# A change to a kernel

A Trainium2 kernel in Tile. Each change is traced through the code before it is run; then its result is given, and at the end why.

## The inputs

From the reference program:

~~~python
D_MODEL = 1024
BATCH = 1
SEQ = 512
DEPTH = 1
DEC_BATCH = 1
DEC_SEQ = 256
PAST_LEN = 128
DA_HEADS = 4
DA_HEAD_DIM = 64
DA_V_DIM = 2 * DA_HEAD_DIM
DA_WIDTH = DA_HEADS * DA_V_DIM
Q_BLOCK = 128
T5_BUCKETS = 32
T5_MAX_DIST = 128
GRID_W = 64
NA_HEADS = 8
NA_HEAD_DIM = 64
NA_WIDTH = NA_HEADS * NA_HEAD_DIM
NA_ROWS_MAX = 8
NA_COLS = 16
SPLIT_SIZES = (
    DA_HEADS * 2 * DA_HEAD_DIM,
    DA_HEADS * 2 * DA_HEAD_DIM,
    DA_WIDTH,
    DA_WIDTH,
    NA_WIDTH,
    NA_WIDTH,
    NA_WIDTH,
    NA_WIDTH,
    2 * D_MODEL,
)
IN_WIDTH = 4 * DA_WIDTH + 4 * NA_WIDTH + 2 * D_MODEL
NORM_EPS = 1e-6
SUBLN_EPS = 1e-5
kernel_name = "gated_diffattn_natten_encoder"
_drawn_inputs = setup_inputs
def setup_inputs(seed: int = 0) -> dict:
    key = jax.random.key(seed)
    ks = jax.random.split(key, 15)
    def nrm(k, shape, scale):
        return jax.random.normal(k, shape, jnp.float32) * scale
    return {
        "x_prompt": nrm(ks[0], (BATCH, SEQ, D_MODEL), 1.0),
        "x_sample": nrm(ks[1], (DEC_BATCH, DEC_SEQ, D_MODEL), 1.0),
        "t5_rel_bias": nrm(ks[2], (T5_BUCKETS, DA_HEADS), 0.5),
        "pre_norm_w": 1.0 + nrm(ks[3], (DEPTH, D_MODEL), 0.05),
        "post_norm_w": 1.0 + nrm(ks[4], (DEPTH, D_MODEL), 0.05),
        "w_in": nrm(ks[5], (DEPTH, D_MODEL, IN_WIDTH), D_MODEL ** -0.5),
        "lambda_q1": nrm(ks[6], (DEPTH, DA_HEAD_DIM), 0.1),
        "lambda_k1": nrm(ks[7], (DEPTH, DA_HEAD_DIM), 0.1),
        "lambda_q2": nrm(ks[8], (DEPTH, DA_HEAD_DIM), 0.1),
        "lambda_k2": nrm(ks[9], (DEPTH, DA_HEAD_DIM), 0.1),
        "subln_w": 1.0 + nrm(ks[10], (DEPTH, DA_V_DIM), 0.05),
        "na_rpb": nrm(ks[11], (DEPTH, NA_HEADS, 2 * NA_ROWS_MAX - 1, 2 * NA_COLS - 1), 0.5),
        "w_o_diff": nrm(ks[12], (DEPTH, DA_WIDTH, D_MODEL), DA_WIDTH ** -0.5),
        "w_o_na": nrm(ks[13], (DEPTH, NA_WIDTH, D_MODEL), NA_WIDTH ** -0.5),
        "w_out": nrm(ks[14], (DEPTH, D_MODEL, D_MODEL), D_MODEL ** -0.5),
    }
def setup_inputs(seed=0):
    import zlib
    import numpy as np
    out = dict(_drawn_inputs(seed))
    spreads = {}
    factors = {'lambda_q1': 3.009, 'lambda_k2': 8.0}
    for name, (base, spread) in spreads.items():
        noise = np.random.default_rng([zlib.crc32(name.encode()), seed]).standard_normal(out[name].shape)
        drawn = base * np.exp(spread * noise) if base else spread * noise
        out[name] = jnp.asarray(drawn.astype(out[name].dtype))
    for name, factor in factors.items():
        out[name] = (out[name] * factor).astype(out[name].dtype)
    return out
~~~

## The kernel

This version passes the check below.

~~~python
from contextlib import ExitStack
import numpy as np
import concourse.bass as bass
import concourse.tile as tile
from concourse import mybir
from concourse.bass_utils import run_bass_kernel_spmd
from concourse.masks import make_identity
F32 = mybir.dt.float32
F32R = mybir.dt.float32r
BF16 = mybir.dt.bfloat16
AF = mybir.ActivationFunctionType
ALU = mybir.AluOpType
P = 128
D = 1024
KT = 8
NP, NS = 512, 256
NT = NP + NS
TT = NT // P
HN = NT // 2
MASKED = -1.0e30
WARM = 9
LAT = dict(st=6.5, tv=2.0, vo=7.0, ss=2.0, s2=4.0, ks=9.0)
def _bucket(rel):
    n = abs(rel)
    b = n if n < 8 else 8 + sum(n >= s for s in (12, 16, 23, 32, 46, 64, 91))
    return b + (16 if rel > 0 else 0)
def _bias_tables(t5, rpb):
    def grid(shape):
        return [a.reshape(-1) for a in np.indices(shape)]
    a = []
    for rows, far in ((8, 48), (4, 32)):
        cq, rq = (x[:, None] for x in grid((P // rows, rows)))
        j, rk = grid((64 + far, rows))
        rel = (rk - rq) * 64 + j - far - cq
        a.append(np.moveaxis(t5[np.vectorize(_bucket)(rel)], -1, 0))
    b = np.full((8, P, 4, 256), MASKED, np.float32)
    def put(kind, own, dr, dc):
        for h in range(8):
            b[h, :, kind][own] = rpb[h][dr[own] + 7, dc[own] + 15]
    def wide(q, k):
        return np.broadcast_arrays(*[x[:, None] for x in q], *[x[None, :] for x in k])
    ci, rq, cj, rk = wide(grid((16, 8)), grid((32, 8)))
    put(0, (cj >= ci) & (cj < ci + 16), rk - rq, cj - ci - 8)
    e, ci, rq, f, cj, rk = wide(grid((2, 8, 8)), grid((2, 16, 8)))
    put(1, e == f, rk - rq, cj + 48 * f - ci - 56 * e)
    for t in range(2):
        ci, rq, cj, rk = wide(grid((32, 4)), grid((64, 4)))
        ci = ci + 32 * t
        start = np.clip(ci - 8, 0, 48)
        put(2 + t, (cj >= start) & (cj < start + 16), rk - rq, cj - ci)
    b = b.reshape(4, 2, P, 4, 256).transpose(0, 2, 3, 1, 4)
    return np.concatenate(a, axis=2), b.reshape(4, P, 2048)
def _ap(t, off, dims):
    return bass.AP(tensor=t.tensor, offset=t.offset + off, ap=[t.ap[0]] + dims)
def encoder(ctx, tc, xT, x_p, x_s, wv, wt, wo, wout, pre_w, post_w, subln, biasA, biasB,
            lams, y_p, y_s):
    nc = tc.nc
    strict = [False]
    class Engine:
        def __init__(self, e):
            self.e = e
        def __getattr__(self, name):
            def call(*a, **k):
                x = getattr(self.e, name)(*a, **k)
                return tc.keep_in_program_order(x) if strict[0] else x
            return call
    vec, act, pol = Engine(nc.vector), Engine(nc.scalar), Engine(nc.gpsimd)
    def mm(*a, **k):
        return tc.keep_in_program_order(nc.tensor.matmul(*a, **k))
    def transpose(*a):
        return tc.keep_in_program_order(nc.tensor.transpose(*a))
    def pool(name, stack=ctx, side="left", **kw):
        return stack.enter_context(tc.tile_pool(name=name, side=side, **kw))
    const = pool("const", bufs=1)
    wpool = pool("wpool", bufs=3)
    hT_ctx = ctx.enter_context(ExitStack())
    hpool = pool("hpool", hT_ctx, bufs=1)
    vB_ctx = ctx.enter_context(ExitStack())
    vBpool = pool("vBpool", vB_ctx, bufs=1)
    vA_ctx = ctx.enter_context(ExitStack())
    vApool = pool("vApool", vA_ctx, bufs=1)
    dps = pool("dps", bufs=4, space=bass.MemoryType.PSUM)
    sps = pool("sps", bufs=2, space=bass.MemoryType.PSUM)
    tps = pool("tps", bufs=2, space=bass.MemoryType.PSUM)
    dpool = pool("dram", bufs=1, space=bass.MemoryType.DRAM)
    def dense_tile(nm):
        return dps.tile([P, 512], F32, tag="d", name=nm)
    def sc_tile(nm):
        return sps.tile([P, 512], F32, tag="s", name=nm)
    def tp_tile(nm):
        return tps.tile([P, 512], F32, tag="t", name=nm)
    prew = const.tile([P, KT], F32, name="prew")
    nc.sync.dma_start(prew, pre_w)
    st = ctx.enter_context(ExitStack())
    spool = pool("start", st, side="right", bufs=1)
    warm = spool.tile([P, 512], BF16, name="warm")
    vec.memset(warm, 0.0)
    warm_ps = tp_tile("warm_ps")
    for _ in range(WARM):
        mm(warm_ps, warm[:, 0:P], warm, start=True, stop=True)
    warm_s = const.tile([P, 1], F32, name="warm_s")
    act.copy(warm_s, warm[:, 0:1])
    ident = const.tile([P, P], F32, name="ident")
    make_identity(nc, ident)
    mhalf = const.tile([P, TT], F32, name="mhalf")
    vec.memset(mhalf, -0.5)
    def load_raw(src, nm):
        raw = wpool.tile([P, 512], F32, tag="raw", bufs=6, name=nm)
        nc.sync.dma_start(raw, src)
        return raw
    def split(raw, nm, dst=None, bufs=3):
        hi = (dst or wpool).tile([P, 512], F32R, tag="hi", bufs=bufs, name=nm + "h")
        lo = (dst or wpool).tile([P, 512], F32R, tag="lo", bufs=bufs, name=nm + "l")
        split_to(hi, lo, raw)
        return hi, lo
    def load_w(src, nm, dst=None, bufs=3):
        return split(load_raw(src, nm), nm, dst, bufs)
    def split_to(hi, lo, src):
        act.copy(hi, src)
        vec.tensor_tensor(lo, src, hi.bitcast(F32), ALU.subtract)
    def tok_rows(xp, xs, j):
        if j < 4:
            return bass.AP(tensor=xp.tensor, offset=xp.offset + 16 * j * D,
                           ap=[[D, 16], [64 * D, 8], [1, D]])
        return bass.AP(tensor=xs.tensor, offset=xs.offset + 32 * (j - 4) * D,
                       ap=[[D, 32], [64 * D, 4], [1, D]])
    xk = [spool.tile([P, NT], F32, name=f"x{k}") for k in range(KT)]
    def sp_dma(*a):
        tc.keep_in_program_order(nc.sync.dma_start(*a))
    def start_loads(k):
        first = slice(0, NT if k else NT // 2)
        sp_dma(xk[k][:, first], xT[:, k, first])
        raws[k] = wpool.tile([P, 512], F32, tag="raw", bufs=6, name=f"wv{k}")
        sp_dma(raws[k], wv[k])
        if k == 0:
            sp_dma(xk[k][:, NT // 2:], xT[:, k, NT // 2:])
    raws = {}
    for k in range(4):
        start_loads(k)
    vA = [vApool.tile([P, 512], F32, name=f"vA{j}") for j in range(TT)]
    vB = [vBpool.tile([P, 512], F32, name=f"vB{j}") for j in range(TT)]
    acc = spool.tile([P, NT], F32, name="acc")
    ones = const.tile([P, P], F32, name="ones")
    vec.memset(ones, 1.0)
    rstd = const.tile([P, TT], F32, name="rstd")
    xp_hl = []
    def h_pair(tag, nm, n=NT):
        return (hpool.tile([P, n], F32R, tag="h" + tag, name="h" + nm),
                hpool.tile([P, n], F32R, tag="l" + tag, name="l" + nm))
    def xprep(k):
        hi, lo = h_pair(f"{k}", f"p{k}")
        xp_hl.append((hi, lo))
        n = NT if k else NT // 2
        for f in [slice(a, a + n) for a in range(0, NT, n)]:
            act.activation(hi[:, f], xk[k][:, f], AF.Copy, scale=prew[:, k:k + 1])
            vec.scalar_tensor_tensor(lo[:, f], xk[k][:, f], prew[:, k:k + 1],
                                           hi[:, f].bitcast(F32), ALU.mult, ALU.subtract)
    def v_psum(nm):
        return [dense_tile(f"{nm}d{i}") for i in range(4)] + [sc_tile(f"{nm}s{i}") for i in range(2)]
    def n_mms(out, xh, xl, whi, wlo, first, last, by_part=False):
        terms = ((xh, whi, first, False), (xh, wlo, False, False), (xl, whi, False, last))
        todo = [(j, o, t) for j, o in out for t in range(3)]
        for j, o, t in sorted(todo, key=lambda x: x[2]) if by_part else todo:
            x, w, a, z = terms[t]
            mm(o, x[:, j * P:(j + 1) * P], w, start=a, stop=z)
    def squares(k):
        o = acc if k == 0 else spool.tile([P, NT], F32, tag="sq", bufs=2, name=f"sq{k}")
        act.activation(o, xk[k], AF.Square)
        if k:
            vec.tensor_tensor(acc, acc, o, ALU.add)
    def rstd_rows():
        rp = [tp_tile("rp0"), tp_tile("rp1")]
        for j in range(TT):
            mm(rp[1][:, NS + j:NS + j + 1], acc[:, j * P:(j + 1) * P], ones[:, 0:1],
               start=True, stop=True)
        ms = spool.tile([P, TT], F32, name="ms")
        vec.tensor_scalar(ms, rp[1][:, NS:NS + TT], 1.0 / D, 1e-6, ALU.mult, ALU.add)
        pol.tensor_tensor(rstd, ms, mhalf, ALU.pow)
        diag = spool.tile([P, TT, P], F32, tag="ty", bufs=4, name="diag")
        vec.tensor_tensor(
            diag, _ap(ident, 0, [[0, TT], [1, P]]), _ap(rstd, 0, [[1, TT], [0, P]]), ALU.mult)
        for j in range(TT):
            mm(rp[j // 4][:, (j % 4) * P:(j % 4 + 1) * P], ones, diag[:, j],
               start=True, stop=True)
        vec.tensor_copy(rb[:, 0:NP], rp[0])
        vec.tensor_copy(rb[:, NP:NT], rp[1][:, 0:NS])
    va_ps = v_psum("va")
    rb = spool.tile([P, NT], F32, name="rb")
    xprep(0)
    for k in range(KT):
        w = split(raws[k], f"wv{k}")
        if k + 4 < KT:
            start_loads(k + 4)
        if k == 0:
            squares(0)
        for q in (1, 2) if k == 0 else (k + 2,):
            if q < KT:
                xprep(q)
                squares(q)
        if k == 4:
            sub8 = const.tile([P, 1], F32, name="sub8")
            nc.sync.dma_start(sub8, subln)
            lv = spool.tile([P, 4, 64], F32, name="lv")
            nc.sync.dma_start(lv, bass.AP(tensor=lams.tensor, offset=lams.offset,
                                          ap=[[0, P], [64, 4], [1, 64]]))
        n_mms(list(enumerate(va_ps)), *xp_hl[k], *w, k == 0, k == KT - 1, k < 2)
        if k == 5:
            rstd_rows()
    def v_out(dst, ps):
        for j in range(TT):
            if j % 2:
                vec.tensor_scalar(dst[j], ps[j], rstd[:, j:j + 1], None, ALU.mult)
            else:
                act.activation(dst[j], ps[j], AF.Copy, scale=rstd[:, j:j + 1])
    w = load_w(wv[KT], "wv8")
    v_out(vA, va_ps)
    X, Y, Z = [None] * KT, [None] * 4, [None] * 4
    N1, N2 = slice(0, HN), slice(HN, NT)
    def sub(eng, o, a, b):
        eng.tensor_tensor(o, a, b, ALU.subtract)
    tys = [None] * 4
    def new_split(d, i, nm, src):
        d[i] = h_pair(f"{nm}{i}", f"{nm}{i}_", src.shape[1])
        split_to(*d[i], src)
    def h_diffs(k):
        ha, hb = xk[k], xk[k + 4]
        ty = tys[k] = spool.tile([P, NT], F32, tag="ty", bufs=4, name=f"ty{k}")
        vec.scalar_tensor_tensor(ha, ha, prew[:, k:k + 1], rb, ALU.mult, ALU.mult)
        sub(vec, ty[:, N1], ha[:, N2], ha[:, N1])
        vec.scalar_tensor_tensor(hb, hb, prew[:, k + 4:k + 5], rb, ALU.mult, ALU.mult)
        sub(vec, ty[:, N2], hb[:, N2], ty[:, N1])
        new_split(Y, k, "y", ty)
    def h_first(k):
        X[k] = h_pair(f"{k}", f"{k}_")
        split_to(*[t[:, N1] for t in X[k]], xk[k][:, N1])
    def h_lower(k):
        new_split(X, k + 4, "", xk[k + 4])
    def h_across(k):
        tz = spool.tile([P, HN], F32, tag="tz", bufs=2, name=f"tz{k}")
        sub(vec, tz, xk[k + 4][:, N2], xk[k][:, N2])
        new_split(Z, k, "z", tz)
    def h_last(k):
        t4 = xk[k][:, N2]
        sub(vec, t4, xk[k + 4][:, N1], tys[k][:, N2])
        split_to(*[t[:, N2] for t in X[k]], t4)
    vec.tensor_scalar(sub8, sub8, 0.8, None, ALU.mult)
    vb_ps = [dense_tile("vbd0"), dense_tile("vbd1"), sc_tile("vbs0"), sc_tile("vbs1"),
             tp_tile("vbt0"), tp_tile("vbt1")]
    ks = (0, 4, 1, 5, 2, 6, 3, 7)
    for n, k in enumerate(ks):
        n_mms(list(enumerate(vb_ps)), *xp_hl[k], *w, n == 0, n == KT - 1)
        if n + 1 < KT:
            w = load_w(wv[KT + ks[n + 1]], f"wv{KT + ks[n + 1]}")
        if k < 4:
            h_diffs(k)
        else:
            h_first(k - 4)
    v_out(vB, vb_ps)
    def blocks(X, Y, Z):
        return {
            "B11": lambda k: [t[:, N1] for t in X[k]], "T4": lambda k: [t[:, N2] for t in X[k]],
            "B21": lambda k: [t[:, N1] for t in X[k + 4]],
            "B22": lambda k: [t[:, N2] for t in X[k + 4]],
            "T1": lambda k: [t[:, N1] for t in Y[k]], "T2": lambda k: [t[:, N2] for t in Y[k]],
            "T3": lambda k: Z[k],
        }
    hblk = blocks(X, Y, Z)
    lsum = const.tile([P, 2], F32, name="lsum")
    for i in range(2):
        vec.tensor_tensor(lv[:, 2 * i], lv[:, 2 * i], lv[:, 2 * i + 1], ALU.mult)
        vec.tensor_reduce(lsum[:, i:i + 1], lv[:, 2 * i], mybir.AxisListType.X, ALU.add)
    act.activation(lsum, lsum, AF.Exp)
    nlam = const.tile([P, 1], F32, name="nlam")
    vec.tensor_tensor(nlam, lsum[:, 1:2], lsum[:, 0:1], ALU.subtract)
    vec.tensor_scalar(nlam, nlam, 0.2, None, ALU.subtract)
    zd = [dpool.tile([P, NT], F32, name=f"zd{k}") for k in range(KT)]
    od = [dpool.tile([P, NT], F32, name=f"od{k}") for k in range(KT)]
    gd = [dpool.tile([P, NT], F32, name=f"gd{k}") for k in range(2 * KT)]
    rows_of = (slice(0, 64), slice(64, P))
    def stack_tiles(nm):
        return tuple(stk.tile([P, NT], F32R, tag="stk", name=nm + a) for a in "hl")
    def make_q(ts, src, n):
        hi, lo = ts[0][:, n], ts[1][:, n]
        act.activation(hi, src, AF.Copy, scale=0.125)
        vec.scalar_tensor_tensor(lo, src, 0.125, hi.bitcast(F32), ALU.mult, ALU.subtract)
    def make_k(ts, src, n):
        split_to(ts[0][:, n], ts[1][:, n], src)
    def score_mms(outs, q, k, qsl, ksl):
        for a, b, first, last in ((0, 0, True, False), (0, 1, False, False), (1, 0, False, True)):
            for m, o in enumerate(outs):
                mm(o, qsl(q[a][rows_of[m]]), ksl(k[b][rows_of[m]]), start=first, stop=last)
    def w_blocks(ia, ib, nm):
        a1, a2, b1, b2 = [load_raw(wt[n, :, s * 512:(s + 1) * 512], f"{nm}{n}{s}")
                          for n in (ia, ib) for s in range(2)]
        s1, s2, s4 = [wpool.tile([P, 512], F32, tag="sum", name=f"{nm}s{i}") for i in (1, 2, 4)]
        vec.tensor_tensor(s1, b1, b2, ALU.add)
        vec.tensor_tensor(s2, s1, a1, ALU.subtract)
        vec.tensor_tensor(b1, a1, b1, ALU.subtract)
        vec.tensor_tensor(s4, a2, s2, ALU.subtract)
        return {"A11": a1, "A12": a2, "A22": b2, "S1": s1, "S2": s2, "S3": b1, "S4": s4}
    def product(ps, w, h, first, nm):
        whi, wlo = split(w, nm)
        more = dict(skip_group_check=not first)
        for k in range(4):
            wh, wl = whi[:, k * P:(k + 1) * P], wlo[:, k * P:(k + 1) * P]
            rh, rl = hblk[h](k)
            mm(ps, wh, rh, start=first and k == 0, stop=False, **more)
            mm(ps, wh, rl, start=False, stop=False, **more)
            mm(ps, wl, rh, start=False, stop=k == 3, **more)
            yield 0.49
    held = []
    def pair(ia, ib, nm, use):
        w = w_blocks(ia, ib, nm)
        def bank(i):
            return dense_tile(f"{nm}x{i}")[:, 0:HN]
        def so_far(t, x):
            m = cpool.tile([P, HN], F32, tag=t, name=f"{nm}{t}")
            act.copy(m, x)
            return m
        def add(o, x):
            vec.tensor_tensor(o, o, x, ALU.add)
        x1 = bank(1)
        yield from product(x1, w["A11"], "B11", True, nm + "p1")
        m1 = so_far("m1", x1)
        if held:
            yield from held.pop()()
        x3 = bank(3)
        yield from product(x3, w["S1"], "T1", True, nm + "p5")
        m5 = so_far("m5", x3)
        yield from product(x1, w["S2"], "T2", False, nm + "p6")
        u2 = so_far("u2", x1)
        x2 = bank(2)
        yield from product(x2, w["A12"], "B21", True, nm + "p2")
        add(m1, x2)
        use(0, 0, m1)
        yield from product(x1, w["S3"], "T3", False, nm + "p7")
        add(m5, x1)
        use(1, 1, m5)
        yield from product(x3, w["S4"], "B22", False, nm + "p3")
        add(u2, x3)
        use(0, 1, u2)
        def tail():
            yield from product(x1, w["A22"], "T4", False, nm + "p4")
            yield from use(1, 0, x1) or ()
        held.append(tail)
    halves = (N1, N2)
    def qk_pair(kind, i, ia):
        nm = f"{kind}{i}"
        made = []
        def use(tile_, half, src):
            if not made:
                made.extend(stack_tiles(f"{a}{nm}") for a in "qk")
            qs, ks = made
            (make_k if tile_ else make_q)(ks if tile_ else qs, src, halves[half])
            if (tile_, half) == (1, 0):
                val[kind + "q", i], val[kind + "k", i] = qs, ks
                return [(kind + "k", i)]
        yield from pair(ia, ia + 1, nm, use)
    def spill_pair(ia, ib, da, db, nm):
        gate = nm[0] == "g"
        def use(tile_, half, src):
            t = src
            if (tile_, half) == (1, 0):
                t = cpool.tile([P, HN], F32, tag="c21", bufs=1, name=f"{nm}c21")
            if gate:
                act.activation(t, src, AF.Tanh, scale=0.5)
            elif t is not src:
                act.copy(t, src)
            src = t
            nc.sync.dma_start((db if tile_ else da)[:, halves[half]], src)
        yield from pair(ia, ib, nm, use)
    def bias_table(kind, n):
        src = (biasA if kind == "A" else biasB)[n]
        t = tabpool.tile([P, 2048], F32, tag="tab", name=f"tab{kind}{n}")
        nc.sync.dma_start(t[:, 0:src.shape[1]], src)
        val["tab" + kind, n] = t
    def a_bias(h, gi, i):
        t = val["tabA", h]
        off, rows, far, cols = ((0, 8, 48, 16), (896, 4, 32, 32))[gi]
        a = off + (far - cols * i) * rows
        return t[:, a:a + 64 * rows].rearrange("p (c r) -> p c r", r=rows)
    def a_group(h, t0, nq, rows, gi):
        nk = nq * P
        x = {}
        key = ("A", h, t0)
        def banks(i):
            nm = f"{h}_{t0}_{i}"
            both = [sc_tile(f"sc{nm}{m}") for m in range(2)]
            for n in range(512 // nk):
                f = slice(n * nk, (n + 1) * nk)
                q0 = t0 + (i + n) * P
                x["sc", i + n] = [sc[:, f] for sc in both]
                score_mms(x["sc", i + n], val["Aq", h], val["Ak", h],
                          lambda t: t[:, q0:q0 + P], lambda t: t[:, t0:t0 + nk])
        def scores(i):
            if nk == 512 or i == 0:
                banks(i)
                for n in range(512 // nk):
                    soft(i + n)
                return (512 // nk) * 3.4 * nk / 2400
            return 0.0
        def soft(i):
            nm = f"{h}_{t0}_{i}"
            b = a_bias(h, gi, i)
            if i == 0:
                x["linv"] = small.tile([P, 4, 2], F32, tag="linv", name=f"linv{h}_{t0}")
                x["ss"] = small.tile([P, 4], F32, tag="ss", name=f"ss{h}_{t0}")
            linv = x["linv"]
            pm = []
            st_ = small.tile([P, 4], F32, tag="st", name=f"st{nm}")
            for m, sc in enumerate(x["sc", i]):
                p = ppool.tile([P, 512], F32, tag="p", name=f"p{nm}{m}")
                vec.tensor_tensor_reduce(
                    out=p[:, 0:nk].rearrange("p (c r) -> p c r", r=rows),
                    in0=sc.rearrange("p (c r) -> p c r", r=rows), in1=b, scale=-1.0,
                    scalar=3.0e38, op0=ALU.add, op1=ALU.min, accum_out=st_[:, m:m + 1])
                act.activation(p[:, 0:nk], p[:, 0:nk], AF.Exp, bias=st_[:, m:m + 1],
                                     scale=-1.0, accum_out=st_[:, 2 + m:3 + m])
                pm.append(p)
            vec.reciprocal(linv[:, i], st_[:, 2:4])
            cf = small.tile([P, 1], F32, tag="cf", name=f"cf{nm}")
            vec.tensor_scalar(cf, linv[:, i, 1:2], st_[:, 2:3], nlam, ALU.mult, ALU.mult)
            vec.scalar_tensor_tensor(pm[0][:, 0:nk], pm[1][:, 0:nk], cf, pm[0][:, 0:nk],
                                           ALU.mult, ALU.add)
            x["p", i] = pm[0]
        def turn(i):
            nm = f"{h}_{t0}_{i}"
            pt = tp_tile(f"pt{nm}")
            for k in range(nq):
                transpose(pt[:, k * P:(k + 1) * P], x["p", i][:, k * P:(k + 1) * P], ident)
            pT = ptpool.tile([P, 512], F32, tag="pT", name=f"pT{nm}")
            act.copy(pT[:, 0:nk], pt[:, 0:nk])
            x["t", i] = pT
            return nq * 0.109
        def pv(i):
            nm = f"{h}_{t0}_{i}"
            if i == 0:
                x["o"] = (tp_tile if t0 == 0 else sc_tile)(f"o{h}_{t0}")
            o = x["o"][:, i * P:(i + 1) * P]
            for k in range(nq):
                mm(o, x["t", i][:, k * P:(k + 1) * P], vA[t0 // P + k][:, h * P:(h + 1) * P],
                   start=k == 0, stop=k == nq - 1)
            jk = ppool.tile([P, P], F32, tag="jk", bufs=3, name=f"jk{nm}")
            act.activation(jk, o, AF.Square, scale=x["linv"][:, i, 0:1],
                                 accum_out=x["ss"][:, i:i + 1])
            if i == nq - 1:
                norm()
            return nq * 0.218
        def norm():
            nm = f"{h}_{t0}"
            fr = small.tile([P, 4], F32, tag="fr", name=f"fr{nm}")
            vec.tensor_scalar(fr[:, 0:nq], x["ss"][:, 0:nq], 1.0 / 128.0, 1e-5,
                                    ALU.mult, ALU.add)
            pol.tensor_tensor(fr[:, 0:nq], fr[:, 0:nq], mhalf[:, 0:nq], ALU.pow)
            vec.tensor_tensor(fr[:, 0:nq], fr[:, 0:nq], x["linv"][:, 0:nq, 0], ALU.mult)
            on = ppool.tile([P, 512], F32, tag="p", name=f"on{nm}")
            for i in range(nq):
                act.activation(on[:, i * P:(i + 1) * P], x["o"][:, i * P:(i + 1) * P],
                                     AF.Copy, scale=fr[:, i:i + 1])
            x["on"] = on
        def out():
            nm = f"{h}_{t0}"
            ot = tp_tile(f"ot{nm}")
            for i in range(nq):
                transpose(ot[:, i * P:(i + 1) * P], x["on"][:, i * P:(i + 1) * P], ident)
            uf = ppool.tile([P, 512], F32, tag="p", name=f"uf{nm}")
            act.activation(uf[:, 0:nk], ot[:, 0:nk], AF.Copy, scale=sub8)
            nc.sync.dma_start(od[h][:, t0:t0 + nk], uf[:, 0:nk])
            return nq * 0.109
        s = {}
        for i in range(nq):
            deps = [(("Ak", h), LAT["ks"])] + ([(key + ("s", i - 1), LAT["ss"])] if i else [])
            s["s", i] = (key + ("s", i), deps, lambda i=i: scores(i))
            s["t", i] = (key + ("t", i), [(key + ("s", i), LAT["st"])], lambda i=i: turn(i))
            s["v", i] = (key + ("v", i), [(key + ("t", i), LAT["tv"])], lambda i=i: pv(i))
        s["o"] = (key + ("o",), [(key + ("v", nq - 1), LAT["vo"])], out)
        return s
    def a_head(h):
        p, q = a_group(h, 0, 4, 8, 0), a_group(h, NP, 2, 4, 1)
        q["s", 0][1].append((p["s", 3][0], 3.0))
        order = [p["s", 0], p["s", 1], p["s", 2], p["t", 0], p["s", 3], p["v", 0], p["t", 1],
                 q["s", 0], p["v", 1], p["t", 2], q["s", 1], p["v", 2], p["t", 3], p["v", 3],
                 q["t", 0], q["v", 0], q["t", 1], q["v", 1]]
        return order, [p["o"], q["o"]]
    def b_pair(pr):
        x = {}
        key = ("B", pr)
        def shape(i):
            if i < 3:
                return (lambda t: t[:, 64 + i * P:64 + (i + 1) * P],
                        lambda t: t[:, i * P:(i + 2) * P],
                        lambda t: t[:, 64 + i * P:64 + (i + 1) * P], (i, i + 1), 0)
            if i == 3:
                return (lambda t: t, lambda t: _ap(t, 0, [[384, 2], [1, 128]]),
                        lambda t: _ap(t, 0, [[448, 2], [1, 64]]), (0, 3), 1)
            return (lambda t: t[:, NP + (i - 4) * P:NP + (i - 3) * P],
                    lambda t: t[:, NP:NT],
                    lambda t: t[:, (i - 4) * P:(i - 3) * P], (4, 5), i - 2)
        def scores(i):
            both = [sc_tile(f"bs{pr}_{i}{hh}") for hh in range(2)]
            for n in range(2):
                f = slice(n * 256, (n + 1) * 256)
                qs, ks = val["Bq", pr], val["Bk", pr]
                qsl, ksl, _, _, _ = shape(i + n)
                if i + n == 3:
                    qe = []
                    for a in range(2):
                        e = stk.tile([P, P], F32R, tag="qe", bufs=2, name=f"qe{pr}_{a}")
                        vec.tensor_copy(e.rearrange("p (a c) -> p a c", a=2),
                                              _ap(qs[a].bitcast(F32), 0, [[448, 2], [1, 64]]))
                        qe.append(e)
                    qs = qe
                score_mms([sc[:, f] for sc in both], qs, ks, qsl, ksl)
            for n in range(2):
                soft(i + n, [sc[:, n * 256:(n + 1) * 256] for sc in both])
            return 0.82
        def soft(i, sc):
            nm = f"{pr}_{i}"
            bt = shape(i)[4]
            p = ppool.tile([P, 512], F32, tag="p", name=f"bp{nm}")
            st_ = small.tile([P, 4], F32, tag="st", name=f"bst{nm}")
            for hh in range(2):
                f = slice(hh * 256, (hh + 1) * 256)
                vec.tensor_tensor_reduce(
                    out=p[:, f], in0=sc[hh], in1=val["tabB", pr][:, bt * 512 + hh * 256:bt * 512 + (hh + 1) * 256], scale=-1.0, scalar=3.0e38,
                    op0=ALU.add, op1=ALU.min, accum_out=st_[:, hh:hh + 1])
                act.activation(p[:, f], p[:, f], AF.Exp, bias=st_[:, hh:hh + 1], scale=-1.0,
                                     accum_out=st_[:, 2 + hh:3 + hh])
            li = small.tile([P, 2], F32, tag="li", name=f"bli{nm}")
            vec.reciprocal(li, st_[:, 2:4])
            for hh in range(2):
                f = slice(hh * 256, (hh + 1) * 256)
                vec.tensor_scalar(p[:, f], p[:, f], li[:, hh:hh + 1], None, ALU.mult)
            x["p", i] = p
        def turn(i):
            nm = f"{pr}_{i}"
            pt = tp_tile(f"bpt{nm}")
            for k in range(4):
                transpose(pt[:, k * P:(k + 1) * P], x["p", i][:, k * P:(k + 1) * P], ident)
            pT = ptpool.tile([P, 512], F32, tag="pT", name=f"bpT{nm}")
            act.copy(pT, pt)
            x["t", i] = pT
            return 0.44
        def pv(i):
            nm = f"{pr}_{i}"
            _, _, osl, vts, _ = shape(i)
            if i in (0, 4):
                x["o"] = tp_tile(f"ob{nm}")
            o_p, pT = x["o"], x["t", i]
            for hh in range(2):
                h = 2 * pr + hh
                for k in range(2):
                    mm(osl(o_p[hh * 64:(hh + 1) * 64]), vB[vts[k]][:, h * 64:(h + 1) * 64],
                       pT[:, (2 * hh + k) * P:(2 * hh + k + 1) * P], start=k == 0, stop=k == 1)
            if i in (3, 5):
                t0, n = (0, NP) if i == 3 else (NP, NS)
                uf = ppool.tile([P, 512], F32, tag="p", name=f"buf{nm}")
                act.copy(uf[:, 0:n], o_p[:, 0:n])
                nc.sync.dma_start(od[4 + pr][:, t0:t0 + n], uf[:, 0:n])
            return 0.88
        s = {}
        first = 0.0 if pr else 2.0
        for i in range(6):
            if i % 2 == 0:
                deps = [(("Bk", pr), LAT["ks"])] + ([(key + ("s", i - 2), LAT["s2"])] if i else [])
                s["s", i] = (key + ("s", i), deps, lambda i=i: scores(i))
            more = [(key + ("t", 2), 2.2)] if i == 3 else []
            s["t", i] = (key + ("t", i),
                         [(key + ("s", i & 6), LAT["st"] + (1.5 if i & 1 else first))] + more,
                         lambda i=i: turn(i))
            s["v", i] = (key + ("v", i), [(key + ("t", i | 1), LAT["tv"])], lambda i=i: pv(i))
        s["s", 4][1].append((key + ("t", 1), LAT["tv"]))
        return [s[a, i] for a, i in (("s", 0), ("s", 2), ("t", 0), ("t", 1), ("s", 4), ("v", 0),
                                     ("v", 1), ("t", 2), ("t", 3), ("v", 2), ("v", 3), ("t", 4),
                                     ("t", 5), ("v", 4), ("v", 5))]
    val, ended = {}, {}
    def weave(dense, steps):
        now, dense_left = 0.0, True
        steps = list(steps)
        while steps or dense_left:
            if steps:
                name, deps, emit = steps[0]
                known = all(d in ended for d, _ in deps)
                ready = max([ended[d] + lat for d, lat in deps], default=0.0) if known else None
                if known and (ready <= now or not dense_left):
                    now = max(now, ready) + emit()
                    ended[name] = now
                    steps.pop(0)
                    continue
            try:
                got = next(dense)
                if isinstance(got, tuple):
                    ended[got] = now
                else:
                    now += got
            except StopIteration:
                dense_left = False
    def dense_work():
        fill = [(2 + 6 * i, 5 + 6 * i, zd[2 * i], zd[2 * i + 1], f"z{i}") for i in range(4)]
        gate = [(24 + 2 * c, 25 + 2 * c, gd[2 * c], gd[2 * c + 1], f"g{c}") for c in range(KT)]
        fill = [fill[0], gate[0], fill[1], gate[1], fill[2], gate[2], fill[3]] + gate[3:]
        per = (2, 1, 1, 1, 1, 1, 1, 1)
        for n in range(8):
            yield from qk_pair("AB"[n // 4], n % 4, 3 * n)
            for _ in range(per[n]):
                yield from spill_pair(*fill.pop(0))
        for f in fill:
            yield from spill_pair(*f)
        yield from held.pop()()
    def bias_step(kind, n):
        def emit():
            bias_table(kind, n)
            return 0.0
        return ((kind, "bias", n), [], emit)
    steps = [bias_step("A", 0)]
    late = []
    for h in range(4):
        ah, outs_ = a_head(h)
        ah.insert(1, bias_step("A", h + 1) if h < 3 else bias_step("B", 0))
        ah[1:1] = late
        late = outs_
        steps += ah
    for pr in range(4):
        bp = b_pair(pr)
        if pr < 3:
            bp.insert(2, bias_step("B", pr + 1))
        bp[2:2] = late
        late = []
        steps += bp
    dense = dense_work()
    for _ in range(4):
        next(dense)
    for rest in (h_lower, h_across, h_last):
        for k in range(4):
            rest(k)
    st.close()
    com = ctx.enter_context(ExitStack())
    cpool = pool("cpool", com, side="right", bufs=2)
    stk = pool("stk", com, side="right", bufs=8)
    ppool = pool("ppool", com, side="right", bufs=5)
    ptpool = pool("ptpool", com, side="right", bufs=2)
    small = pool("small", com, side="right", bufs=4)
    tabpool = pool("tabpool", com, side="right", bufs=2)
    weave(dense, steps)
    vA_ctx.close()
    vB_ctx.close()
    com.close()
    p4 = ctx.enter_context(ExitStack())
    u = []
    for k in reversed(range(KT)):
        up = pool(f"u{k}", p4, side="right", bufs=1)
        u.insert(0, tuple(up.tile([P, NT], F32R, name=f"u{a}{k}") for a in "hl"))
        if k == 6:
            tzpool = pool("tzpool", p4, side="right", bufs=1)
    gpool = pool("gpool", p4, side="right", bufs=5)
    zpool = pool("zpool", p4, side="right", bufs=2)
    more = ExitStack()
    ztmp = pool("ztmp", more, side="right", bufs=2)
    gates = {}
    def load_gate(c, s):
        g = gates[c, s] = gpool.tile([P, NT], F32, tag="g", name=f"gt{c}{s}")
        nc.sync.dma_start(g, gd[2 * c + s])
    cs = (0, 4, 1, 5, 2, 6, 3, 7)
    order = [(c, s) for s in range(2) for c in cs[:3]] + [(c, s) for c in cs[3:] for s in range(2)]
    raw_o, split_o, y_ps = {}, {}, {}
    def o_raw(n):
        if n < len(order):
            c, s = order[n]
            raw_o[n] = load_raw(wo[c, :, s * 512:(s + 1) * 512], f"wo{c}{s}")
    def o_split(n):
        split_o[n] = split(raw_o.pop(n), "wo%d%d" % order[n])
    for n in range(3):
        o_raw(n)
    o_split(0)
    def u_prep(k):
        zp = zpool if k % 2 or k > 3 else ztmp
        zt = zp.tile([P, NT], F32, tag="zt", name=f"zt{k}")
        ot = zp.tile([P, NT], F32, tag="ot", name=f"ot{k}")
        nc.sync.dma_start(zt, zd[k])
        nc.sync.dma_start(ot, od[k])
        act.activation(zt, zt, AF.Silu)
        vec.tensor_tensor(zt, zt, ot, ALU.mult)
        act.activation(u[k][0], zt, AF.Copy, scale=0.5)
        vec.scalar_tensor_tensor(u[k][1], zt, 0.5, u[k][0].bitcast(F32), ALU.mult, ALU.subtract)
    for k in range(4):
        u_prep(k)
    for n in range(5):
        load_gate(*order[n])
    more.close()
    hT_ctx.close()
    mpool = pool("mpool", bufs=1)
    xpool = pool("xpool", bufs=1)
    MX, MY, MZ = [None] * KT, [None] * 4, [None] * 4
    part = {}
    def m_pair(nm, n=NT):
        return (mpool.tile([P, n], F32R, name="mh" + nm), mpool.tile([P, n], F32R, name="ml" + nm))
    def m_split(pr, f, src):
        split_to(pr[0][:, f], pr[1][:, f], src)
    def merge_first(c, m):
        k = c % 4
        if c < 4:
            MX[k], MY[k] = m_pair(f"x{k}"), m_pair(f"y{k}")
            ty = zpool.tile([P, NT], F32, tag="ot", name=f"mty{k}")
            m_split(MX[k], N1, m[:, N1])
            sub(vec, ty[:, N1], m[:, N2], m[:, N1])
            m_split(MY[k], N1, ty[:, N1])
            part[k] = m, ty
            return
        ha, ty = part[k]
        MX[c], MZ[k] = m_pair(f"x{c}"), m_pair(f"z{k}", HN)
        sub(vec, ty[:, N2], m[:, N2], ty[:, N1])
        tz = tzpool.tile([P, HN], F32, tag="tz", bufs=1, name=f"mtz{k}")
        if k < 3:
            merge_diffs(pol, ha, ty, tz, m)
        m_split(MY[k], N2, ty[:, N2])
        part[k] = ha, ty, tz, m
    def merge_diffs(eng, ha, ty, tz, m):
        sub(eng, tz, m[:, N2], ha[:, N2])
        sub(eng, ha[:, N2], m[:, N1], ty[:, N2])
    def merge_x(k):
        m_split(MX[k + 4], slice(0, NT), part[k][3])
    def merge_last(k):
        ha, ty, tz, m = part[k]
        if k == 3:
            merge_diffs(vec, ha, ty, tz, m)
        m_split(MZ[k], slice(0, HN), tz)
        m_split(MX[k], N2, ha[:, N2])
    def rb_tile(src, nm, where):
        t = where.tile([P, 512], F32, tag="rb", bufs=4, name=nm)
        nc.sync.dma_start(t, src)
        return t
    def x_right(k, where):
        return [rb_tile(wout[q + k, 1], f"wx{k}{q}", where) for q in (0, 4)]
    def x_sum(k):
        S.append(xpool.tile([P, 512], F32, tag="sum", bufs=4, name=f"xs{k}"))
        pol.tensor_tensor(S[k], *x_right(k, xpool), ALU.add)
    A11, A12, A21, A22, S = [], [], [], [], []
    def gate_mults(n):
        c, s = order[n]
        g = gates[c, s]
        for i, y in enumerate(y_ps.pop(n)):
            vec.scalar_tensor_tensor(g[:, halves[i]], g[:, halves[i]], 1.0, y, ALU.add, ALU.mult)
        if s:
            mf = zpool.tile([P, NT], F32, tag="zt", name=f"mf{c}")
            vec.tensor_tensor(mf, gates[c, 0], gates[c, 1], ALU.add)
            return c, mf
    ws = {}
    def x_split(prod, k, src, *where):
        nm = f"x{prod}{k}"
        if where:
            t = ws[prod, k] = [w[0].tile([P, 512], F32R, tag=w[1], bufs=w[2], name=nm + a)
                               for w, a in zip(where, "hl")]
            split_to(*t, src)
        else:
            ws[prod, k] = split(src, nm)
    pending = None
    gates_at = {4: (5,), 5: (6, 7), 6: (8, 9)}
    gates_at.update({n: (n + 2, n + 3) for n in range(8, 13, 2)})
    for n, (c, s) in enumerate(order):
        if n == 12:
            strict[0] = True
        bank = (dense_tile, sc_tile, dense_tile)[n % 3]
        ps = y_ps[n] = [bank(f"y{c}{s}{i}")[:, 0:HN] for i in range(2)]
        whi, wlo = split_o.pop(n)
        for k in range(4):
            wh, wl = whi[:, k * P:(k + 1) * P], wlo[:, k * P:(k + 1) * P]
            uh, ul = u[4 * s + k]
            for w_, r_, a, z in ((wh, uh, k == 0, False), (wh, ul, False, False),
                                 (wl, uh, False, k == 3)):
                for i in range(2):
                    mm(ps[i], w_, r_[:, halves[i]], start=a, stop=z)
        o_raw(n + 3)
        if n + 1 < len(order):
            o_split(n + 1)
        if n < 2:
            for k in (4 + 2 * n, 5 + 2 * n):
                u_prep(k)
        merged = gate_mults(n - 1) if n else None
        for i in gates_at.get(n, ()):
            load_gate(*order[i])
        if pending is not None:
            merge_last(pending)
            pending = None
        if merged:
            merge_first(*merged)
            if merged[0] >= 4:
                pending = merged[0] - 4
                merge_x(pending)
        if 6 <= n < 10:
            x_sum(n - 6)
        if n in (11, 12):
            for t, a in zip(x_right(n - 11, xpool), (A21, A22)):
                a.append(t)
        if n == 13:
            A11 += [load_raw(wout[k, 0], f"wx{k}a") for k in range(4)]
        if n == 14:
            x_split(1, 0, A11[0])
            x_split(1, 1, A11[1], (wpool, "sum", 3), (wpool, "sum", 3))
        if n == 15:
            x_split(1, 2, A11[2])
    mblk = blocks(MX, MY, MZ)
    def x_mms(x, prod, blk, k, i, first=False, f=slice(0, 512)):
        sh, sl = [a[:, i * P:(i + 1) * P] for a in mblk[blk](k)]
        w = ws[prod, k]
        more = dict(skip_group_check=not first)
        mm(x[:, f], sh, w[0][:, f], start=first and k == 0, stop=False, **more)
        mm(x[:, f], sh, w[1][:, f], start=False, stop=False, **more)
        mm(x[:, f], sl, w[0][:, f], start=False, stop=k == 3, **more)
    def x_product(xs, prod, blk, first=False, steps=None):
        for k, i in steps or [(k, i) for k in range(4) for i in range(3)]:
            x_mms(xs[i], prod, blk, k, i, first)
    x1 = [tp_tile("o1t0"), tp_tile("o1t1"), sc_tile("o1s")]
    x3 = [sc_tile("o3s"), dense_tile("o3d0"), dense_tile("o3d1")]
    c, mf = gate_mults(15)
    x_split(1, 3, A11[3])
    x_product(x1, 1, "B11", True)
    x_split(5, 0, S[0])
    merge_first(c, mf)
    x_split(5, 1, S[1])
    merge_x(3)
    merge_last(3)
    p4.close()
    fpool = pool("fpool", side="right", bufs=1)
    kpool = pool("kpool", side="right", bufs=1)
    xrpool = pool("xrpool", side="right", bufs=1)
    for k in (2, 3):
        for t, a in zip(x_right(k, fpool), (A21, A22)):
            a.append(t)
    A12 += [load_raw(wout[4 + k, 0], f"wx{k}c") for k in range(4)]
    postb = kpool.tile([P, D], F32, name="postb")
    nc.sync.dma_start(postb, bass.AP(tensor=post_w.tensor, offset=post_w.offset,
                                     ap=[[0, P], [1, D]]))
    sq = kpool.tile([P, TT, 3], F32, name="sq")
    vec.memset(sq, 1e-6)
    rs = kpool.tile([P, TT], F32, name="rs")
    m1, m5, u2, y4 = [[kpool.tile([P, 512], F32, name=f"{nm}_{i}") for i in range(3)]
                      for nm in ("m1", "m5", "u2", "y4")]
    yt = [(m1[j], y4[j]) if j < 3 else (u2[j - 3], m5[j - 3]) for j in range(TT)]
    def so_far(m, xs):
        for i in range(3):
            act.copy(m[i], xs[i])
    def add(o, x):
        vec.tensor_tensor(o, o, x, ALU.add)
    def use(b, t, src, last=False, tiles=range(3)):
        for i in tiles:
            j = i + 3 * t
            jk = fpool.tile([P, 512], F32, tag="jk", bufs=2, name=f"jk{b}{j}")
            act.activation(jk, src[i], AF.Square, scale=1.0 / 32.0, accum_out=sq[:, j, b:b + 1])
        for i in tiles:
            j = i + 3 * t
            if last:
                root(j)
            vec.tensor_tensor(yt[j][b], src[i], postb[:, b * 512:(b + 1) * 512], ALU.mult)
    def root(j):
        r = rs[:, j:j + 1]
        vec.tensor_reduce(r, sq[:, j], mybir.AxisListType.X, ALU.add)
        pol.tensor_tensor(r, r, mhalf[:, 0:1], ALU.pow)
    def finish(j):
        rows = tok_rows(y_p, y_s, j)
        for s, y in enumerate(yt[j]):
            vec.scalar_tensor_tensor(y, y, rs[:, j:j + 1], xr[j][:, s * 512:s * 512 + 512],
                                     ALU.mult, ALU.add)
            (act if s and j == 2 else nc.sync).dma_start(
                bass.AP(tensor=rows.tensor, offset=rows.offset + s * 512,
                        ap=list(rows.ap[:2]) + [[1, 512]]), y)
    def s2(k):
        pol.tensor_tensor(S[k], S[k], A11[k], ALU.subtract)
    def s4(k):
        pol.tensor_tensor(S[k], A12[k], S[k], ALU.subtract)
    s2(0)
    s2(1)
    x_split(5, 2, S[2])
    s2(2)
    so_far(m1, x1)
    x_split(5, 3, S[3])
    s2(3)
    x_product(x3, 5, "T1", True)
    for k in range(4):
        pol.tensor_tensor(A21[k], A11[k], A21[k], ALU.subtract)
    for k in range(4):
        x_split(6, k, S[k])
        s4(k)
        if k == 1:
            so_far(m5, x3)
    x_product(x1, 6, "T2")
    for k in range(4):
        x_split(3, k, S[k])
        if k == 1:
            so_far(u2, x1)
    x_product(x3, 3, "B22")
    for k in range(4):
        x_split(4, k, A22[k], (kpool, "x4h", 4), (xpool, "sum", 4))
        x_split(7, k, A21[k])
        if k == 1:
            for i in range(3):
                add(u2[i], x3[i])
    x_product(x1, 7, "T3")
    xr = [None] * TT
    for j in (3, 4, 5, 0, 1, 2):
        xr[j] = xrpool.tile([P, D], F32, tag="xr", bufs=6, name=f"xr{j}")
        nc.sync.dma_start(xr[j], tok_rows(x_p, x_s, j))
    use(0, 1, u2)
    for k in range(4):
        x_split(2, k, A12[k])
        if k == 1:
            for i in range(3):
                add(m5[i], x1[i])
    x2 = [dense_tile(f"o2d{i}") for i in range(3)]
    x_product(x2, 2, "B21", True)
    use(1, 1, m5, True)
    for j in range(3, TT):
        finish(j)
    for i in range(3):
        for k in range(4):
            x_mms(x1[i], 4, "T4", k, i)
    for i in range(3):
        add(m1[i], x2[i])
    use(0, 0, m1)
    for i in range(3):
        use(1, 0, x1, True, (i,))
        finish(i)
def _layout(i):
    x_p = np.ascontiguousarray(i["x_prompt"][0])
    x_s = np.ascontiguousarray(i["x_sample"][0])
    xp = x_p.reshape(8, 64, D).transpose(1, 0, 2).reshape(NP, D)
    xs = x_s.reshape(4, 64, D).transpose(1, 0, 2).reshape(NS, D)
    xT = np.concatenate([xp, xs]).T.reshape(KT, P, NT).transpose(1, 0, 2)
    w = i["w_in"][0]
    def cols(a, n):
        return w[:, a:a + n].reshape(KT, P, n).transpose(1, 0, 2)
    def rows(m):
        return m.reshape(KT, P, 512)
    order = []
    for h in range(4):
        order += [h * P, 512 + h * P, 1536 + h * P]
    for h in range(4):
        order += [2048 + h * P, 2560 + h * P, 3584 + h * P]
    for c in range(8):
        order += [4096 + c * P, 5120 + c * P]
    wt = np.stack([cols(a, P).reshape(P, 1024) for a in order])
    wv = np.concatenate([rows(w[:, a:a + 512]) for a in (1024, 3072)])
    wo = np.concatenate([i["w_o_diff"][0], i["w_o_na"][0]])
    wo = wo.reshape(KT, P, KT, P).transpose(2, 1, 0, 3).reshape(KT, P, 1024)
    wx = i["w_out"][0]
    wout = wx.reshape(KT, P, 2, 512).transpose(0, 2, 1, 3)
    bias_a, bias_b = _bias_tables(i["t5_rel_bias"], i["na_rpb"][0])
    lams = np.stack([i[n][0] for n in ("lambda_q1", "lambda_k1", "lambda_q2", "lambda_k2")])
    return {
        "xT": xT, "x_p": x_p, "x_s": x_s, "wv": wv, "wt": wt, "wo": wo, "wout": wout,
        "pre_w": i["pre_norm_w"][0].reshape(KT, P).T, "post_w": i["post_norm_w"][0],
        "subln": i["subln_w"][0].reshape(P, 1), "biasA": bias_a, "biasB": bias_b, "lams": lams,
    }
def kernel(**inputs):
    import concourse.bacc as bacc
    arrays = {k: np.ascontiguousarray(v) for k, v in
              _layout({k: np.asarray(v) for k, v in inputs.items()}).items()}
    nc = bacc.Bacc("TRN2", target_bir_lowering=False, num_devices=1)
    args = [nc.dram_tensor(n, a.shape, mybir.dt.from_np(a.dtype), kind="ExternalInput").ap()
            for n, a in arrays.items()]
    outs = [nc.dram_tensor(n, s, F32, kind="ExternalOutput").ap()
            for n, s in (("y_p", (NP, D)), ("y_s", (NS, D)))]
    with tile.TileContext(nc) as tc, ExitStack() as ctx:
        encoder(ctx, tc, *args, *outs)
    r = run_bass_kernel_spmd(nc, [arrays], core_ids=[0])
    res = r.results[0]
    return res["y_p"].reshape(1, NP, D), res["y_s"].reshape(1, NS, D)
~~~

## The check

Each version is built for the chip and then run in the instruction-level simulator with its race detector on. The run must end, and the outputs must be finite and agree with the reference within bounds. A version can fail by a data race, a semaphore race, a deadlock, NaN or inf, wrong values, a read of memory that it has not written, or a refusal by the build. The simulator fills memory that was never written with NaN and refuses most reads of bytes that still belong to an earlier tile. Tile gives a tile its slot at its first write; tiles of one tag take their slots in the order in which the code first writes them, while other ready work may be reordered; a deadlock over slots is found when the kernel is built.

## Change 1, to the kernel above

~~~diff
--- before.py
+++ after.py
@@ -158,9 +158,10 @@
     def v_psum(nm):
         return [dense_tile(f"{nm}d{i}") for i in range(4)] + [sc_tile(f"{nm}s{i}") for i in range(2)]
     def n_mms(out, xh, xl, whi, wlo, first, last, by_part=False):
-        terms = ((xh, whi, first, False), (xh, wlo, False, False), (xl, whi, False, last))
+        terms = ((xh, whi, first, False), (xh, wlo, False, last and by_part),
+                 (xl, whi, False, last and not by_part))
         todo = [(j, o, t) for j, o in out for t in range(3)]
-        for j, o, t in sorted(todo, key=lambda x: x[2]) if by_part else todo:
+        for j, o, t in sorted(todo, key=lambda x: -x[2] % 3) if by_part else todo:
             x, w, a, z = terms[t]
             mm(o, x[:, j * P:(j + 1) * P], w, start=a, stop=z)
     def squares(k):
@@ -168,22 +169,24 @@
         act.activation(o, xk[k], AF.Square)
         if k:
             vec.tensor_tensor(acc, acc, o, ALU.add)
-    def rstd_rows():
-        rp = [tp_tile("rp0"), tp_tile("rp1")]
+    rp = []
+    def mean_squares():
+        rp.extend([tp_tile("rp0"), tp_tile("rp1")])
         for j in range(TT):
             mm(rp[1][:, NS + j:NS + j + 1], acc[:, j * P:(j + 1) * P], ones[:, 0:1],
                start=True, stop=True)
         ms = spool.tile([P, TT], F32, name="ms")
         vec.tensor_scalar(ms, rp[1][:, NS:NS + TT], 1.0 / D, 1e-6, ALU.mult, ALU.add)
         pol.tensor_tensor(rstd, ms, mhalf, ALU.pow)
-        diag = spool.tile([P, TT, P], F32, tag="ty", bufs=4, name="diag")
         vec.tensor_tensor(
             diag, _ap(ident, 0, [[0, TT], [1, P]]), _ap(rstd, 0, [[1, TT], [0, P]]), ALU.mult)
+    def rstd_rows():
         for j in range(TT):
             mm(rp[j // 4][:, (j % 4) * P:(j % 4 + 1) * P], ones, diag[:, j],
                start=True, stop=True)
         vec.tensor_copy(rb[:, 0:NP], rp[0])
         vec.tensor_copy(rb[:, NP:NT], rp[1][:, 0:NS])
+    diag = spool.tile([P, TT, P], F32, tag="ty", bufs=4, name="diag")
     va_ps = v_psum("va")
     rb = spool.tile([P, NT], F32, name="rb")
     xprep(0)
@@ -203,8 +206,12 @@
             lv = spool.tile([P, 4, 64], F32, name="lv")
             nc.sync.dma_start(lv, bass.AP(tensor=lams.tensor, offset=lams.offset,
                                           ap=[[0, P], [64, 4], [1, 64]]))
-        n_mms(list(enumerate(va_ps)), *xp_hl[k], *w, k == 0, k == KT - 1, k < 2)
+        outs = list(enumerate(va_ps))
+        for o in (outs[:3], outs[3:]) if k == 0 else (outs,):
+            n_mms(o, *xp_hl[k], *w, k == 0, k == KT - 1, k < 2)
         if k == 5:
+            mean_squares()
+        if k == 6:
             rstd_rows()
     def v_out(dst, ps):
         for j in range(TT):
@@ -864,9 +871,11 @@
                 bass.AP(tensor=rows.tensor, offset=rows.offset + s * 512,
                         ap=list(rows.ap[:2]) + [[1, 512]]), y)
     def s2(k):
-        pol.tensor_tensor(S[k], S[k], A11[k], ALU.subtract)
+        vec.tensor_tensor(S[k], S[k], A11[k], ALU.subtract)
     def s4(k):
-        pol.tensor_tensor(S[k], A12[k], S[k], ALU.subtract)
+        vec.tensor_tensor(S[k], A12[k], S[k], ALU.subtract)
+    def s3(k):
+        vec.tensor_tensor(A21[k], A11[k], A21[k], ALU.subtract)
     s2(0)
     s2(1)
     x_split(5, 2, S[2])
@@ -876,9 +885,8 @@
     s2(3)
     x_product(x3, 5, "T1", True)
     for k in range(4):
-        pol.tensor_tensor(A21[k], A11[k], A21[k], ALU.subtract)
-    for k in range(4):
         x_split(6, k, S[k])
+        s3(k)
         s4(k)
         if k == 1:
             so_far(m5, x3)
~~~

### Trace

1. The hunks, in order.
- `n_mms`: the `stop` flag moves to term 1 when `by_part`; the sort key becomes `-x[2] % 3`. Touches the PSUM tiles of `va_ps` and `vb_ps`.
- `rstd_rows` is cut into `mean_squares` and `rstd_rows`; `rp` becomes an outer list; `diag` (tag "ty", bufs 4) is made earlier, outside both functions.
- The `va` loop: at k == 0 the outputs go in two groups of three; `mean_squares()` after k == 5, `rstd_rows()` after k == 6.
- `s2`, `s4` go from `pol` to `vec`; new `s3` on `vec` over `A21`, `A11`.
- The separate `A21` loop goes; `s3(k)` runs between `x_split(6, k, S[k])` and `s4(k)`.

2. The sort key. Python parses `-x[2] % 3` as `(-x[2]) % 3`: t=0 gives 0, t=1 gives 2, t=2 gives 1. The order is t = 0, 2, 1: (xh,whi), (xl,whi), (xh,wlo). Does the start flag still come first? Term 0 carries `first` and sorts first. The last term in this order is t=1, which carries `last and by_part`. With `by_part` False the order is 0, 1, 2 and the stop is on t=2. In use, `by_part` is k < 2 while `last` is k == 7, so in the va loop the stop is on t=2 at k=7. The vb call leaves `by_part` False, so its stop is also on t=2 at n=7. Each bank gets one start and one stop, both at the ends.

3. The grouping at k == 0. `outs[:3]` is j=0..2 and `outs[3:]` is j=3..5, as (j, o) pairs, so j still selects `x[:, j*P:(j+1)*P]`. For j=0..2 the columns are 0..383, which is NT//2 = 384: exactly the half written by `xprep(0)`'s first pass. Each j has its own full-bank tile: dps 4, sps 2. Do interleaved groups clear each other's bits? By the Trainium skill's PSUM page, `first_mm` clears the whole bank on the written quadrants; here six groups sit in six banks, so nothing is cleared across them. At k=1 the call has outs in one group, by_part True, first False: order 0, 2, 1 over all six. Accumulation is a sum, so only rounding order changes.

4. PSUM slots. `rp` takes two tps tiles ("t", bufs 2). `warm_ps` was the first "t" tile. rp0 and rp1: which is written first? In `mean_squares`, only `rp[1]` is written; rp0 is first written in `rstd_rows` by j=0. Tile gives slots at first write: warm_ps slot 0, rp1 slot 1, then rp0 takes slot 0 once warm_ps is released (its matmuls are done, and none reads it). The old code had the same write order within one function. Next "t" tiles are `vbt0`, `vbt1`, written after the va loop, following the `rb` copies. No "t" tile is written between k=5 and k=6.

5. Accumulation in rp[1]. The six column matmuls write columns 256..261 with start and stop both True. Then diag matmuls write rp[1] columns 0..127 (j=4) and 128..255 (j=5), start True. Those clear the bank's bits, but columns 256..261 are finished and no later matmul accumulates into them. `ms` reads 256..261 on VectorE before `rstd`, which feeds `diag`, which feeds the matmuls; so the read is ordered ahead by data, and Tile tracks same-bank accesses besides. rb reads columns 0..255 (NS=256) after.

6. What lies between the two halves: at k=6 the loop does `split(raws[6])`, no `start_loads` (10 ≥ 8), `q = 8` so no xprep, then `n_mms` for k=6. Is `acc` complete at k=5? xprep and squares for q: k=0 gives 1, 2; k=1 gives 3; k=5 gives 7. So squares(7) is issued at k=5 before `mean_squares()`. All eight squares are in. `ones` and `mhalf` are set earlier.

7. Names. `diag` is read by closures `mean_squares` and `rstd_rows`; it is assigned in `encoder` before the loop, so bound at call. `rp` is a list extended, not reassigned, so no local shadowing. `rb` is assigned in `encoder` after the defs but before the calls. `ms` stays local.

8. Tag "ty", bufs 4: diag, then ty0..ty3. Five tiles, four slots. The shape `[P, TT, P]` is 6·128·4 = 3072 bytes, the same as `[P, NT]` F32. Slot is given at first write, and diag's first write is the `vec.tensor_tensor` in `mean_squares`, before `h_diffs(0)`. ty3 reuses diag's slot; diag's last readers are the j=0..5 matmuls in `rstd_rows`, issued at k=6, before the vb loop. Those wait on nothing from ty3. No cycle. Moving the `tile()` call earlier changes nothing, since diag's first write still comes before those of ty0..ty3.

9. `rstd_rows` at k=6 versus `v_out(vA, ...)`: rstd is written in `mean_squares`, and rb is first read in `h_diffs(0)` after the loop. Written by then.

10. The tail: engine legality. `S`, `A11`, `A12`, `A21` are F32 SBUF tiles; `vec.tensor_tensor` with two SBUF inputs starts both at partition 0, one quadrant, so the hang rule of the vector page is not met. Outputs in place at identical addresses, the same element: `S[k]` over `S[k]` (in0 for s2, in1 for s4), `A21[k]` in in1. `tensor_tensor` has no 2-port mode by that page, so elementwise in-place streaming holds.

11. Order and strictness. `strict[0]` is True from n == 12, so every `vec` and `act` call here is pinned. Could a pinned order create a slot cycle? Sequence on `vec`: s2(0), s2(1), x_split(5,2) lo, s2(2), x_split(5,3) lo, s2(3); S[2] is split before s2(2) overwrites it, S[3] before s2(3). S[0], S[1] were split for product 5 earlier. Values hold.

12. The loop after T1. k=0: x_split(6,0,S0) writes hi/lo ("hi","lo", bufs 3), s3(0), s4(0). s3 needs A21[0] and A11[0]. s4(0) needs A12[0], loaded into "raw" (bufs 6). Does A12's load wait on something behind it? A11 takes four raw slots and two of the six are free once the wo raws are split, so A12[0] and A12[1] take those; A12[2], A12[3] need A11 slots released.

13. A11's last reader is now `s3(k)`, after `x_split(6, k)`. Before, all four A21 subtractions ran on `pol`, which waits on nothing in the vec queue. Now: A12[2] must wait for the first A11 tile's release. Slots rotate or come free: raw tiles in order are wo..., A11[0..3], A12[0..3]. A12[0], A12[1] sit in the two slots whose last wo raws were split at n ≤ 14. A12[2] waits for s3(0), A12[3] for s3(1). On vec: s3(0), s4(0) needs A12[0]; s3(1), s4(1) needs A12[1]; s4(2) needs A12[2], after s3(0); s4(3) needs A12[3], after s3(1). Each wait points backwards. Do sync loads queued behind block it? `postb` and A21[2], A21[3] matter: A21[2..3] are loaded from fpool ahead of A12, so s3(2), s3(3) do not wait behind A12[3].

14. x_split slots: product 5 takes pairs 5,0..5,3 in 3 slots; x_split(6,0) hi needs (5,1)'s slot released by T1 matmuls k=1, whose inputs precede on vec. x_split(6,1) waits on T1 k=2, (6,2) on k=3, (6,3) on (6,0)'s T2 matmul k=0, into x1. T2 k=0 needs `m1` copies of x1, already issued on act before, and MY from merge_last, done. so_far(m5, x3) is on act at k=1, after T1. Does T2 wait on s3 or s4? No: only on ws[6]. s4(0) overwrites S[0] after its split read it. Then x_split(3,k) reads S after s4, and x_split(7,k) reads A21 after s3.

15. S tag "sum" in xpool, bufs 4: x4l pairs in x_split(4,k) take S[k]'s slot after x_split(3,k), as before; the mover of s4 does not extend S's life past it. `pol` keeps `root`'s pow only.

16. Weighing: the riskiest access is s4(2)/s4(3) on the pinned vec queue waiting for A12 loads freed by s3(0)/s3(1); the earlier place of s3(k) in the same loop closes it. The PSUM flags, slot order and values all hold. The forecast is a pass.

Verdict before the run: it passes the check (chance of passing: 90 in 100).

### Result

The version passed the check. It also gave the right result on a Trainium2 chip.

## Why change 1 passed

A near version deadlocked:

~~~text
DeadlockException: Deadlock detected!
Tile wx2c_6341 (needed by I-6342, InstDMACopy from kernel.py::109) is waiting for a slot of tag 'raw' of pool 'wpool' (bufs=6); all of that tag's slots are held by wx0a_6143, wx0c_6337, wx1a_6145, wx1c_6339, wx2a_6147, wx3a_6149.
If the tiles on a line above must be live at the same time, raise bufs= for their tag or give some of them another tag.
  line 970, in kernel: with tile.TileContext(nc) as tc, ExitStack() as ctx:
~~~

From that version to this one:

~~~diff
--- before.py
+++ after.py
@@ -210,5 +210,5 @@
         for o in (outs[:3], outs[3:]) if k == 0 else (outs,):
             n_mms(o, *xp_hl[k], *w, k == 0, k == KT - 1, k < 2)
-        if k == 4:
+        if k == 5:
             mean_squares()
         if k == 6:
@@ -887,4 +887,5 @@
     for k in range(4):
         x_split(6, k, S[k])
+        s3(k)
         s4(k)
         if k == 1:
@@ -893,5 +894,4 @@
     for k in range(4):
         x_split(3, k, S[k])
-        s3(k)
         if k == 1:
             so_far(u2, x1)
~~~

The easiest place to break is the raw-tile slots in the tail. `raw` has `bufs=6`. The four `A11` tiles hold four slots, and `A12[0]` and `A12[1]` take the other two. `A12[2]` and `A12[3]` must wait until an `A11` tile is released, and the last reader of `A11[k]` is `s3(k)`. From `n == 12`, `strict[0] = True` keeps the `vec` calls in program order. `s4(2)` reads `A12[2]`, so with these six slots and every `s3` on `vec`, at least one `s3` must stand ahead of it on that queue; here `s3(0)` is the first. The added `s3(k)` before `s4(k)` does this: `s3(0)` and `s3(1)` release slots before `s4(2)` and `s4(3)` need the loads.

The near version had `s3(k)` in the next loop, after `x_split(3, k, S[k])`, so every `s3` followed every `s4`. Its message names the cycle: `wx2c_6341` (`A12[2]`) waits for a `raw` slot while `wx0a`, `wx1a`, `wx2a`, `wx3a` (`A11`) and `wx0c`, `wx1c` hold all six. `s4(2)` waits for `wx2c`, and the `s3` that would free a slot stands behind `s4(2)`.

In the kernel before the change, the `A21` subtractions stood before all `s4` calls, both on `pol`. The deciding rule, that a load waits for a slot of its tag to be released, comes from the message; the order comes from the code.

The trace in hindsight. Step 13 decided it: `s3(0)` and `s3(1)` free slots before `s4(2)` and `s4(3)` need `A12[2]` and `A12[3]`. The near version's message shows the same six holders.

False in step 13: "waits on nothing in the vec queue". On `pol`, `s2(2)` and `s2(3)` overwrote `S[2]` and `S[3]` after the `vec` subtracts of `x_split(5, 2, S[2])` and `x_split(5, 3, S[3])` had read them.

False in step 14: "MY from merge_last". `MY` is filled in `merge_first`. Also "No: only on ws[6]": the low part of `x_split(6, 1, …)` follows `s3(0)` and `s4(0)` on pinned `vec`.

False in step 15: "`root`'s pow only". `pol` also does `x_sum`, `merge_diffs` for `k < 3`, and the powers in `mean_squares` and `norm`.

The run settles the open slot and value doubts.

To carry over. When arithmetic moves onto an engine queue held in program order, check for each tile waiting for a slot that the last reader freeing that slot stands ahead of the first instruction on that queue which needs the waiting tile.
